# A change to a kernel

A Trainium2 kernel in raw Bass. Each change is traced through the code before it is run; then its result is given, and at the end why.

## The inputs

From the reference program:

~~~python
D_MODEL = 1024
BATCH = 1
SEQ = 256
DEPTH = 2
DEC_BATCH = 8
DEC_SEQ = 4
PAST_LEN = 256
PAGE_SIZE = 128
N_A_LAYERS = DEPTH // 2
N_B_LAYERS = DEPTH - N_A_LAYERS
GDN_DK = 128
GDN_DV = 128
GDN_HEADS = D_MODEL // GDN_DK
GDN_QK = GDN_HEADS * GDN_DK
GDN_VW = GDN_HEADS * GDN_DV
GDN_CONV_CH = 2 * GDN_QK + GDN_VW
GDN_IN = GDN_CONV_CH + GDN_VW + 2 * GDN_HEADS
CONV_W = 4
GDN_CHUNK = 64
DIFF_HEADS = 8
DIFF_DH = D_MODEL // (2 * DIFF_HEADS)
ROPE_THETA = 10000.0
Q_BLOCK = 128
N_GROUPS = 4
EXP_PER_GROUP = 8
N_EXPERTS = N_GROUPS * EXP_PER_GROUP
D_FF_EXPERT = 512
TOP_K = 2
MOE_BLOCK = 128
EPS = 1e-6
kernel_name = 'yoco_gdn_diffattn_hmoe_step'
F32 = jnp.float32
~~~

The reference program's inputs, by name, type and shape:

~~~text
x_prompt: float32 [1, 256, 1024]
x_sample: float32 [8, 4, 1024]
state_delta: float32 [1, 8, 8, 128, 128]
state_conv: float32 [1, 8, 3, 3072]
cache_k: float32 [20, 128, 8, 128]
cache_v: float32 [20, 128, 8, 128]
page_table: int32 [8, 2]
norm_a: float32 [1, 1024]
w_in_a: float32 [1, 1024, 4112]
conv_w_a: float32 [1, 4, 3072]
a_log: float32 [1, 8]
dt_bias: float32 [1, 8]
onorm_a: float32 [1, 128]
w_out_a: float32 [1, 1024, 1024]
kv_norm: float32 [1024]
w_kv: float32 [1024, 2048]
norm_b: float32 [1, 1024]
w_q_b: float32 [1, 1024, 1024]
lam_b: float32 [1, 4, 64]
subln_b: float32 [1, 128]
w_out_b: float32 [1, 1024, 1024]
norm_m: float32 [2, 1024]
w_rg: float32 [2, 1024, 4]
b_rg: float32 [2, 4]
w_re: float32 [2, 1024, 32]
b_re: float32 [2, 32]
w_gate_e: float32 [2, 32, 1024, 512]
w_up_e: float32 [2, 32, 1024, 512]
w_down_e: float32 [2, 32, 512, 1024]
final_norm: float32 [1024]
~~~

## The kernel

This version passes the check below. Parts that the changes do not touch are left out, as marked.

~~~python
import math
from contextlib import ExitStack
import numpy as np
import concourse.bass as bass
from concourse import mybir
F32 = mybir.dt.float32
U32 = mybir.dt.uint32
I32 = mybir.dt.int32
ACT = mybir.ActivationFunctionType
ALU = mybir.AluOpType
AX = mybir.AxisListType
D_MODEL = 1024
SEQ = 256
DEC_BATCH = 8
DEC_SEQ = 4
PAST_LEN = 256
# ... lines 17 to 24 left out
DH = 64
N_GROUPS = 4
EXP_PER_GROUP = 8
N_EXPERTS = 32
# ... lines 29 to 32 left out
T_DEC = DEC_BATCH * DEC_SEQ
T_ALL = SEQ + T_DEC
TILE_ROWS = [128, 128, T_DEC]
TOK_TILES = len(TILE_ROWS)
KT = D_MODEL // 128
# ... lines 38 to 72 left out
def gdn_constants():
# ... lines 74 to 88 left out
    lane, tok = p[:, None], np.arange(T_DEC)[None, :]
# ... lines 90 to 96 left out
def gdn_phase(nc, m):
    ctx, sems = ExitStack(), []
    with ctx:
# ... lines 100 to 106 left out
        resid, ident, ones = m["resid"], m["ident"], m["ones"]
# ... lines 108 to 137 left out
        w_out = m["ring"][2][:].rearrange("p a n -> p (a n)").rearrange("p (h n) -> p h n", h=H)
# ... lines 139 to 186 left out
        start, own = 0, {}
# ... lines 188 to 199 left out
        B = [ctx.enter_context(nc.psum_tensor(f"gdn_bank{i}", [128, 512], F32)) for i in range(8)]
# ... lines 201 to 246 left out
        def _(sp):
# ... lines 248 to 312 left out
            for p in range(PAIRS):
                if p == PAIRS - 1:
                    sp.wait_ge(s["proj"], 8 * PAIRS)
                    sp.dma_start(w_out[:, H - 2:], w_out_rows[:, H - 2:]).then_inc(s["wout_z_in"], 16)
# ... lines 317 to 325 left out
                if p == PAIRS - 2:
                    sp.wait_ge(s["proj"], 8 * PAIRS - 2)
                    sp.dma_start(w_out[:, 0:H - 2], w_out_rows[:, 0:H - 2]).then_inc(s["wout_in"], 16)
# ... lines 329 to 332 left out
                if p == PAIRS - 1:
# ... lines 334 to 340 left out
                    sp.wait_ge(s["kv_kept"], 18 * PAIRS)
# ... lines 342 to 354 left out
            sp.wait_ge(s["out_made"], 5)
# ... lines 356 to 358 left out
        def _(pool):
            P = nc.gpsimd
            for a in range(2):
                P.memset(cin[:, a, :, 0:CONV_W - 1], 0.0).then_inc(s["prior_kept"], 1)
            P.memset(ends[:], 0.0).then_inc(s["prior_kept"], 1)
            pool.wait_ge(s["prior_kept"], 3)
            pool.wait_ge(s["own_in"], 16)
            def tails(p):
                if p:
                    pool.wait_ge(s["ends_turned"], p)
                for a in range(2):
                    pool.wait_ge(s["proj_kept"], 12 * p + 6 * a + 6)
                    pool.wait_ge(s["rows_kept"], 2 * p + 2)
                    P.tensor_copy(ends[:, a, :, 0:3], cin[:, a, :, SEQ:SEQ + 3]).then_inc(s["ends_copied"], 1)
                    for j in range(3):
                        P.tensor_copy(ends[:, a, j, 3:27].rearrange("p (b c) -> p b c", c=3), dec_cols(a, j)[:, :, DEC_SEQ:]).then_inc(s["ends_copied"], 1)
            def decay(p, a):
# ... lines 376 to 380 left out
                P.tensor_tensor(Sn[:, a], Sd[:, a], eLast[:, 2:, 2 * p + a:2 * p + a + 1].broadcast_to([128, DEC_BATCH, DK]), ALU.mult).then_inc(s["Sn_decayed"], 1)
# ... lines 382 to 397 left out
        def _(act):
# ... lines 399 to 404 left out
            for t in range(NT):
# ... lines 406 to 409 left out
                A.activation(sq[0:r, :], resid[0:r, t, :], ACT.Square, accum_out=ss[0:r, t:t + 1]).then_inc(s["squares"], 1)
            act.wait_ge(s["squares"], NT + 1)
            A.activation(ss[:, :], ss[:, :], ACT.Sqrt, scale=1.0 / D_MODEL, bias=small[:, 0:1]).then_inc(s["roots"], 1)
# ... lines 413 to 442 left out
            def logs(p):
                for a in range(2):
                    act.wait_ge(s["sums2"], 2 * p + a + 1)
                    A.activation(rn[:, a, :], sum_bank(p, a)[:, 0:T_ALL], ACT.Ln, bias=small[:, 0:1]).then_inc(s["logs2"], 1)
# ... lines 447 to 455 left out
            def head_logs(p):
                for a in range(2):
# ... lines 458 to 460 left out
                    A.activation(osum[:, a, :], YB[a][:, 0:T_ALL], ACT.Ln, scale=1.0 / DK, bias=small[:, 1:2]).then_inc(s["olog"], 1)
            def roots(p):
                act.wait_ge(s["logs2"], 2 * p + 2)
                for a in range(2):
                    A.activation(rn[:, a], rn[:, a], ACT.Exp, scale=-0.5).then_inc(s["roots2"], 1)
            def head_roots(p):
                act.wait_ge(s["olog"], 2 * p + 2)
                A.activation(osum[:], osum[:], ACT.Exp, scale=-0.5).then_inc(s["oroot"], 1)
            def decays(p):
                for a in range(2):
                    act.wait_ge(s["D_in"], 2 * p + a + 1)
                    A.activation(D[:, a, 0:256], D[:, a, 0:256], ACT.Exp).then_inc(s["D_made"], 1)
                    A.activation(D[0:T_DEC, a, 256:], D[0:T_DEC, a, 256:], ACT.Exp).then_inc(s["D_made"], 1)
                for a in range(2):
# ... lines 475 to 478 left out
                    A.activation(eGB[:, a, :], rows_b[:, 0, a, :], ACT.Exp).then_inc(s["eGB_made"], 1)
            def turned(p):
                for a in range(2):
# ... lines 482 to 485 left out
                    for t in range(2):
                        kt, vt = YB[a][:, 256 * t:256 * t + 128], YB[a][:, 256 * t + 128:256 * t + 256]
                        A.activation(vb[:, a, t, :], vt, ACT.Copy, scale=beta[:, t, h:h + 1]).then_inc(s["kv_kept"], 1)
                        A.activation(kg[:, a, t, :], kt, ACT.Copy, scale=beG[:, t, h:h + 1]).then_inc(s["kv_kept"], 1)
                        A.activation(kd[:, a, t, :], kt, ACT.Copy, scale=eL[:, t, h:h + 1]).then_inc(s["kv_kept"], 1)
                act.wait_ge(s["kv_T"], 3 * p + 3)
                for a in range(2):
                    h = 2 * p + a
                    kt, vt = CB[0][0:T_DEC, 256 * a:256 * a + 128], CB[0][0:T_DEC, 256 * a + 128:256 * a + 256]
                    for dst, src, by in ((vb, vt, beta), (kg, kt, beG)):
                        A.activation(dst[0:T_DEC, a, 2, :], src, ACT.Copy, scale=by[0:T_DEC, 2, h:h + 1]).then_inc(s["kv_kept"], 1)
                    if h == 0:
                        act.wait_ge(s["eLr_made"], 1)
                    A.activation(kd[:, a, 2, :], CB[0][:, 256 * a:256 * a + 128], ACT.Copy, scale=eLr[:, h:h + 1]).then_inc(s["kv_kept"], 1)
# ... lines 500 to 513 left out
            A.activation(gt[:], gt[:], ACT.Exp).then_inc(s["exp_out"], 1)
            A.activation(beta[:], beta[:], ACT.Exp).then_inc(s["exp_out"], 1)
            A.activation(ab_bias[:, 0, :], ab_bias[:, 0, :], ACT.Exp).then_inc(s["exp_out"], 1)
# ... lines 517 to 522 left out
            A.activation(eG[:], G[:], ACT.Exp).then_inc(s["decays_out"], 1)
            A.activation(eL[:], eL[:], ACT.Exp).then_inc(s["decays_out"], 1)
            A.activation(eLast[:], eLast[:], ACT.Exp).then_inc(s["decays_out"], 1)
# ... lines 526 to 575 left out
        def _(dve):
            V = nc.vector
            n_links = [0]
            def link(ins):
                n_links[0] += 1
                ins.then_inc(s["v"], 1)
                dve.wait_ge(s["v"], n_links[0])
# ... lines 583 to 599 left out
            for t in range(NT):
                r = rows[t]
                V.tensor_scalar(rdiag[0:r, at[t]], ident[0:r, 0:r], ss[0:r, t:t + 1], None, ALU.mult).then_inc(s["diag_made"], 1)
# ... lines 603 to 855 left out
            for n, i in enumerate(OUT_ORDER):
                t, j = divmod(i, 2)
                dve.wait_ge(s["out_made"], n + 1)
                if t < 2:
                    half = resid[:, t, 512 * j:512 * j + 512]
                    V.tensor_tensor(half, half, (YB[0], YB[1], CB[0], PB[1])[i][:, :], ALU.add).then_inc(s["out_kept"], 1)
                else:
                    for c in range(4):
                        cols = resid[0:T_DEC, 2, 256 * c:256 * c + 256]
                        V.tensor_tensor(cols, cols, PB[0][32 * c:32 * c + 32, 0:256], ALU.add).then_inc(s["out_kept"], 1)
            dve.wait_ge(s["out_kept"], 8)
        @block.tensor
        def _(pe):
# ... lines 869 to 931 left out
            def sample_states(p):
                pe.wait_ge(s["uB_made"], 2 * p + 2)
                pe.wait_ge(s["kv_kept"], 18 * p + 18)
# ... lines 935 to 941 left out
            def out_part(i, heads, bank, first, final):
                t, j = divmod(i, 2)
                for n, h in enumerate(heads):
                    if t < 2:
                        last = T.matmul(bank[:, :], ozT[:, h, at[t]], w_out[:, h, 512 * j:512 * j + 512], start=(first and n == 0), stop=(final and n == len(heads) - 1))
                    else:
                        for c in range(4):
                            last = T.matmul(bank[32 * c:32 * c + 32, 0:256], ozT[:, h, at[2]], w_out[:, h, 256 * c:256 * c + 256], start=(first and n == 0), stop=(final and n == len(heads) - 1),
                                            tile_position=(0, 32 * c))
# ... lines 951 to 961 left out
            def chain(p):
# ... lines 963 to 993 left out
                for n in range(1, LEVELS):
                    for a in range(2):
                        pe.wait_ge(s["T_kept"], T_after(p, n - 1, a))
                        if n == 1:
                            pe.wait_ge(s["kv_kept"], 18 * p + 6 * a + 6)
# ... lines 999 to 1012 left out
                    if not more:
                        i, half = divmod(n - 1, 2)
                        if n == 1:
                            pe.wait_ge(s["oz_made"], PAIRS - 2)
                            pe.wait_ge(s["wout_in"], 16)
# ... lines 1018 to 1025 left out
                    for a in range(2):
                        pe.wait_ge(s["Y_kept"], 14 * p + (2 * a + 2 if n == 1 else 4 + 2 * (n - 2) + a + 1))
                        if n == 1 and a == 0:
                            pe.wait_ge(s["kv_kept"], 18 * p + 18)
# ... lines 1030 to 1052 left out
                for a in range(2):
                    pe.wait_ge(s["W_kept"], 2 * p + a + 1)
                    for b in range(DEC_BATCH):
                        w, g = divmod(b, 4)
                        last = T.matmul(NB[a][32 * g:32 * g + 32, 128 * w:128 * w + 128], WQ[:, a, 2 * SEQ + 32 * w:2 * SEQ + 32 * w + 32], Sd[:, a, b, :], start=True, stop=True, tile_position=(0, 32 * g))
# ... lines 1058 to 1064 left out
                for a in range(2):
# ... lines 1066 to 1069 left out
                    for g in range(4):
                        T.matmul(YB[a][32 * g:32 * g + 32, 256:384], TU2[:, a, 1, :], vb[0:T_DEC, a, 2, :], start=True, stop=False, tile_position=(0, 32 * g))
# ... lines 1072 to 1122 left out
            for t in range(NT):
                r = rows[t]
                last = T.transpose(YB[0][0:2 * H, at[t]], gb[0:r, t].rearrange("p x h -> p (x h)"), ident[0:r, 0:r])
# ... lines 1126 to 1139 left out
            for i in OUT_ORDER:
# ... lines 1141 to 1143 left out
                out_part(i, range(H - 2, H), bank, i < 3, True).then_inc(s["out_made"], 1)
            for _ in range(4):
                T.matmul(CB[1][:, 0:128], ident[:, :], ones[:, :], start=True, stop=True)
# ... lines 1147 to 1153 left out
def attn_constants():
    c = {}
    half = DH // 2
    p = np.arange(128)
    pos = np.stack([p, 128 + p, PAST_LEN + p % DEC_SEQ], 1).astype(np.float32)
# ... lines 1159 to 1167 left out
    pair = np.arange(DEC_BATCH // 2)
    seen = (kb[None, None, :] == 2 * pair[None, :, None] + rb[:, None, None]) & (kq[None, None, :] <= rq[:, None, None])
    c["new_keys"] = np.where(seen, 0.0, -FAR)
# ... lines 1171 to 1176 left out
def attn_phase(nc, m):
    ctx, sems = ExitStack(), []
    with ctx:
# ... lines 1180 to 1185 left out
        at = [slice(128 * t, 128 * t + rows[t]) for t in range(NT)]
        resid, ident, ones = m["resid"], m["ident"], m["ones"]
        ss = sb("ss", [128, NT])
        rstd = sb("rstd", [128, NT])
        cosr = sb("cosr", [128, NT, DH // 2])
        sinr = sb("sinr", [128, NT, DH // 2])
# ... lines 1192 to 1199 left out
        Pu = sb("P", [128, 2, SCORES * 2])
        aTu = sb("aT", [128, 2, 3, 128])
        mxu = sb("mx", [128, 2, 4])
        smu = sb("sm", [128, H, 2, 2])
# ... lines 1204 to 1206 left out
        P = sb("sP", [128, T_ALL])
        aT = sb("saT", [128, 3, 64])
        mx = sb("smx", [128, 2])
        sm = sb("ssm", [128, 2])
# ... lines 1211 to 1214 left out
        XK = sb("XK", [128, 2, KT, T_ALL])
# ... lines 1216 to 1221 left out
        QB = flat[1][:, 0:2048].rearrange("p (b h r) -> p b h r", b=DEC_BATCH, h=H)
        w_out = flat[2].rearrange("p (h n) -> p h n", h=H)
        sq = Pu[:].rearrange("p u n -> p (u n)")[:, 0:1024]
        BB = [ctx.enter_context(nc.psum_tensor(f"at_pair{i}", [128, 2, 512], F32)) for i in range(2)]
        B = [BB[0][:, 0, :], BB[0][:, 1, :], BB[1][:, 0, :], BB[1][:, 1, :]]
        STEPS = DEC_BATCH // 2
        assert STEPS == H // 2
        B += [ctx.enter_context(nc.psum_tensor(f"at_bank{i}", [128, 512], F32)) for i in range(4, 8)]
        s = {n: sem(n) for n in (
            "squares roots inverse turns_made xT_made xT_kept lam_in lam_out kv_made kv_kept rotated q_rotated stored "
            "dT_made dT_kept QB_clear QB_made K0_in K1_in V_in KT_made KTd_kept KTa_kept S_made S_kept S_exp a_made aT_made aT_kept od_made od_kept "
            "rows_kept od_T od_sq od_sum od_log od_root od_done qk_T qkT_kept sc_made sc_kept sc_exp pa_made paT_made paT_kept o_made o_kept on_sq on_floor on_log on_root on_made onT_made onT_kept "
            "wout_in out_made out_kept v").split()}
        slot_in = m["attn_w"]
        outs = [(m["k_prompt"][0].rearrange("l h e -> l (h e)"), m["k_sample"].rearrange("b l h e -> (b l) (h e)")),
                (m["v_prompt"][0].rearrange("l h e -> l (h e)"), m["v_sample"].rearrange("b l h e -> (b l) (h e)"))]
        caches = [m["cache_k"].rearrange("n s h e -> s n (h e)"), m["cache_v"].rearrange("n s h e -> s n (h e)")]
        kbanks, vbanks, qbanks, few = (B[5], B[6]), (B[7], B[2]), (B[1], B[0]), B[3]
        turned_keys, S_bank, V_bank = (B[4], B[5]), B[6], B[7]
        out_banks = (B[5], B[4], B[6], B[7])
        few_out = B[3]
        turned_out = {(0, 0): B[4], (1, 0): B[5], (0, 1): B[0], (1, 1): B[2]}
        EARLY = H // 2
        block = ctx.enter_context(nc.Block())
        @block.sync
        def _(sp):
# ... lines 1248 to 1257 left out
            def rows_out(j):
                for t in range(NT):
                    dst = outs[j][0][at[t], :] if t < 2 else outs[j][1]
                    sp.dma_start(dst, kvq[j][0:rows[t], t, :]).then_inc(s["stored"], 16)
            sp.wait_ge(m["attn_in"], 16 * 5)
            sp.wait_ge(s["kv_made"], 7)
            keys(0, 0)
            keys(0, 1)
# ... lines 1266 to 1271 stand in the diff
            for pair in range(1, STEPS):
                if pair < STEPS - 1:
                    sp.wait_ge(s["KT_made"], 8 * pair + 4)
                    keys(pair + 1, 0)
                sp.wait_ge(s["od_made"], pair)
                values(pair)
# ... lines 1278 to 1288 stand in the diff
            m["prefetch"](sp, 1, (0, 2))
            sp.wait_ge(s["od_made"], STEPS)
            m["prefetch"](sp, 1, (1,))
            sp.wait_ge(s["stored"], 16 * 2 * NT)
            sp.wait_ge(s["od_done"], 1)
            sp.wait_ge(s["onT_kept"], 4)
            m["prefetch"](sp, 1, (6, 7, 8))
        @block.gpsimd
        def _(pool):
            pool.wait_ge(s["kv_made"], 7)
            nc.gpsimd.memset(QB[:, :, :, :], 0.0).then_inc(s["QB_clear"], 1)
        @block.scalar
        def _(act):
            A = nc.scalar
            act.wait_ge(s["squares"], 1)
            for t in range(NT):
                r = rows[t]
                A.activation(sq[0:r, :], resid[0:r, t, :], ACT.Square, accum_out=ss[0:r, t:t + 1]).then_inc(s["squares"], 1)
                act.wait_ge(s["squares"], t + 2)
            A.activation(rstd[:, :], ss[:, :], ACT.Sqrt, scale=1.0 / D_MODEL, bias=m["eps"][:, 0:1]).then_inc(s["roots"], 1)
            A.preload_act_table_set("natural_log_exp_and_others")
            act.wait_ge(s["lam_in"], 1)
            A.activation(lam[:, 0:2], lam[:, 0:2], ACT.Exp).then_inc(s["lam_out"], 1)
            act.wait_ge(s["inverse"], 1)
            def v_kept(half, t, made):
                act.wait_ge(s["kv_made"], made)
                src = vbanks[t] if t < 2 else few
                A.activation(v_t[0:rows[t], t, 512 * half:512 * half + 512], src[0:rows[t], :], ACT.Copy, scale=rstd[0:rows[t], t:t + 1]).then_inc(s["kv_kept"], 1)
# ... lines 1317 to 1321 left out
            A.copy(qTd[:, :, :], B[4][:, 0:256].rearrange("p (h r) -> p h r", h=H)).then_inc(s["dT_kept"], 1)
            for b in range(2):
                A.copy(XK[:, b, :, PAST_LEN:], B[4][:, 256:512].rearrange("p (h r) -> p h r", h=H)).then_inc(s["dT_kept"], 1)
            v_kept(1, 0, 13)
            v_kept(1, 1, 14)
            def keys_kept(pair, b, j):
                act.wait_ge(s["KT_made"], 8 * pair + 4 * b + j + 1)
                if pair and b == 0 and j == 1:
                    act.wait_ge(s["S_made"], pair)
# ... lines 1331 to 1337 stand in the diff
                A.copy(qkT[:, u, 1, :], BB[u][:, 0, 256:512]).then_inc(s["qkT_kept"], 1)
            def head_exp(i, u):
                act.wait_ge(s["sc_kept"], 2 * i + u + 1)
                for t in range(2):
                    for c in range(2):
                        lo = SCORES * c + 128 * t
                        n = 128 * (t + 1)
                        A.activation(Pu[:, u, lo:lo + n], Pu[:, u, lo:lo + n], ACT.Exp, bias=mxu[:, u, 2 * t + c:2 * t + c + 1],
                                     scale=DH ** -0.5, accum_out=smu[:, 2 * i + u, t, c:c + 1]).then_inc(s["sc_exp"], 1)
# ... lines 1347 to 1349 left out
            def head_out(i, u):
# ... lines 1351 to 1354 left out
                for t in range(2):
                    A.activation(o_junk[:, t, :], V_bank[:, 256 * u + 128 * t:256 * u + 128 * t + 128], ACT.Square, accum_out=o_ss[:, t, h:h + 1]).then_inc(s["on_sq"], 1)
                A.copy(o_t[:, 0:2, 128 * h:128 * h + 128], V_bank[:, 256 * u:256 * u + 256].rearrange("p (t e) -> p t e", t=2)).then_inc(s["o_kept"], 1)
            def rows_turned(t, j):
                act.wait_ge(s["onT_made"], 2 * j + t + 1)
                A.activation(oT[:, 4 * j:4 * j + 4, at[t]], turned_out[t, j][:, :].rearrange("p (h r) -> p h r", h=4), ACT.Copy, scale=subln[:, 0:1]).then_inc(s["onT_kept"], 1)
# ... lines 1361 to 1366 left out
            for i in range(STEPS):
# ... lines 1368 to 1373 left out
                if i == 2:
                    act.wait_ge(s["on_floor"], 1)
                    A.activation(o_ss[:, :, 0:EARLY], o_ss[:, :, 0:EARLY], ACT.Ln, scale=1.0 / DK).then_inc(s["on_log"], 1)
                    act.wait_ge(s["on_log"], 1)
                    A.activation(o_ss[:, :, 0:EARLY], o_ss[:, :, 0:EARLY], ACT.Exp, scale=-0.5).then_inc(s["on_root"], 1)
# ... lines 1379 to 1390 left out
                else:
                    act.wait_ge(s["od_sum"], 1)
                    A.activation(rot[:, 0:256], S_bank[:, 0:256], ACT.Ln, scale=1.0 / DK, bias=m["eps"][:, 0:1]).then_inc(s["od_log"], 1)
                    act.wait_ge(s["od_log"], 1)
                    A.activation(rot[:, 0:256], rot[:, 0:256], ACT.Exp, scale=-0.5).then_inc(s["od_root"], 1)
# ... lines 1396 to 1398 left out
            A.activation(o_ss[:, :, EARLY:], o_ss[:, :, EARLY:], ACT.Ln, scale=1.0 / DK).then_inc(s["on_log"], 1)
            act.wait_ge(s["on_log"], 2)
            A.activation(o_ss[:, :, EARLY:], o_ss[:, :, EARLY:], ACT.Exp, scale=-0.5).then_inc(s["on_root"], 1)
# ... lines 1402 to 1404 left out
        def _(dve):
            V = nc.vector
            st = {"n": 0}
            def link(ins):
                st["n"] += 1
                ins.then_inc(s["v"], 1)
                dve.wait_ge(s["v"], st["n"])
            V.memset(ss[:], 1.0).then_inc(s["squares"], 1)
            dve.wait_ge(m["attn_in"], 16 * 5)
            for x in range(2):
                for t in range(NT):
                    for j in range(2 if t < 2 else 1):
                        dve.wait_ge(s["xT_made"], 2 * t + j + 1)
                        w = 4 if t < 2 else KT
                        V.tensor_tensor(XK[:, x, 4 * j:4 * j + w, at[t]], B[2 * t + j][:, 0:w * rows[t]].rearrange("p (k r) -> p k r", k=w),
                                        gains[:, x, 4 * j:4 * j + w].unsqueeze(2).broadcast_to([128, w, rows[t]]), ALU.mult).then_inc(s["xT_kept"], 1)
            for j in range(2):
                link(V.tensor_tensor(lam_in[:, 2 * j, :], lam_in[:, 2 * j, :], lam_in[:, 2 * j + 1, :], ALU.mult))
                ins = V.tensor_reduce(lam[:, j:j + 1], lam_in[:, 2 * j, :], AX.X, ALU.add)
# ... lines 1424 to 1427 left out
            for a, b in ((cosr, m["cos"]), (sinr, m["sin"])):
                V.tensor_tensor(a[:], b, rstd[:, :].unsqueeze(2).broadcast_to([128, NT, DH // 2]), ALU.mult).then_inc(s["turns_made"], 1)
# ... lines 1430 to 1435 left out
            def rotate(half, dst, bank, t, lane):
                r = rows[t]
                G = 512 // DH
                x = bank[lane:lane + r, :].rearrange("p (g a d) -> p g a d", g=G, a=2)
                c, sn = (a[0:r, t, :].unsqueeze(1).broadcast_to([r, G, DH // 2]) for a in (cosr, sinr))
# ... lines 1441 to 1450 left out
            def tiles_rotated(dst, banks, done, before, made):
                for t in range(2):
                    dve.wait_ge(s["kv_made"], made + t)
# ... lines 1454 to 1457 left out
            dve.wait_ge(s["kv_made"], 7)
# ... lines 1459 to 1463 left out
            dve.wait_ge(s["kv_made"], 10)
# ... lines 1465 to 1470 left out
            dve.wait_ge(s["QB_clear"], 1)
            for c in range(2):
                for h in range(H):
                    V.tensor_copy(QB[64 * c:64 * c + 64, :, h, 16 * c + 4 * (h % 4):16 * c + 4 * (h % 4) + 4],
                                  qTd[64 * c:64 * c + 64, h, :].rearrange("p (b q) -> p b q", q=DEC_SEQ)).then_inc(s["QB_made"], 1)
            def keys_kept(pair, b, j):
                dve.wait_ge(s["KT_made"], 8 * pair + 4 * b + j + 1)
                if pair and b == 0 and j == 0:
                    dve.wait_ge(s["S_made"], pair)
# ... lines 1480 to 1490 stand in the diff
                link(V.reciprocal(sm[:, 1:2], sm[:, 0:1]))
                V.tensor_scalar(few_halves[:, :], m["halves"][:, :], sm[:, 1:2], coef[:, 0:1], ALU.mult, ALU.mult).then_inc(s["a_made"], 1)
            def sample_turned(pair):
                dve.wait_ge(s["aT_made"], pair + 1)
                if pair:
                    dve.wait_ge(s["od_made"], pair)
                V.tensor_copy(aT[:, 0:2, :], S_bank[:, 288:416].rearrange("p (i r) -> p i r", i=2)).then_inc(s["aT_kept"], 1)
                V.tensor_copy(aT[0:T_DEC, 2, :], S_bank[0:T_DEC, 416:480]).then_inc(s["aT_kept"], 1)
            def sample_rows(pair):
                dve.wait_ge(s["od_made"], pair + 1)
                V.tensor_copy(rot[:, :], V_bank[:, :]).then_inc(s["rows_kept"], 1)
            def sample_out(pair):
                dve.wait_ge(s["od_T"], pair + 1)
                for b in range(2):
                    for f in range(2):
                        base, lo = 64 * b + 48 * f + 12, 16 * (b * f)
                        own = S_bank[:, lo:lo + 496].rearrange("p (j r) -> p j r", j=4)[:, :, base - lo:base - lo + DEC_SEQ]
                        first = 8 * pair + (SEQ + DEC_SEQ * b)
                        V.tensor_copy(oT[:, 4 * f:4 * f + 4, first:first + DEC_SEQ], own).then_inc(s["od_kept"], 1)
            def scores(i, u):
# ... lines 1511 to 1515 left out
                V.tensor_reduce(mxu[:, u, 0:2], v[:, :, 0:128], AX.X, ALU.max)
                link(V.tensor_reduce(mxu[:, u, 2:4], v[:, :, 128:384], AX.X, ALU.max))
                V.tensor_scalar(mxu[:, u, :], mxu[:, u, :], -(DH ** -0.5), None, ALU.mult).then_inc(s["sc_kept"], 1)
# ... lines 1519 to 1527 left out
            def floors(j):
                own = slice(EARLY * j, EARLY * j + EARLY)
                first = smu[:, own, :, 0].rearrange("p h t -> p t h")
                link(V.scalar_tensor_tensor(floor[:, :, own], first, EPS * DK, first, ALU.mult, ALU.mult))
            def floored(j):
                own = slice(EARLY * j, EARLY * j + EARLY)
                dve.wait_ge(s["on_sq"], 2 * EARLY * (j + 1))
                V.tensor_tensor(o_ss[:, :, own], o_ss[:, :, own], floor[:, :, own], ALU.add).then_inc(s["on_floor"], 1)
            def heads_normed(j):
                dve.wait_ge(s["o_kept"], EARLY * (j + 1))
                dve.wait_ge(s["on_root"], j + 1)
                for t in range(2):
                    v = o_t[:, t, 512 * j:512 * j + 512].rearrange("p (h e) -> p h e", h=EARLY)
                    V.tensor_tensor(v, v, o_ss[:, t, EARLY * j:EARLY * j + EARLY].unsqueeze(2).broadcast_to([128, EARLY, 128]), ALU.mult).then_inc(s["on_made"], 1)
# ... lines 1542 to 1576 left out
            dve.wait_ge(s["out_made"], 1)
            for g in range(4):
                V.tensor_tensor(resid[0:T_DEC, 2, 256 * g:256 * g + 256], resid[0:T_DEC, 2, 256 * g:256 * g + 256], few_out[32 * g:32 * g + 32, 0:256], ALU.add).then_inc(s["out_kept"], 1)
            for t in range(2):
                for j in range(2):
                    dve.wait_ge(s["out_made"], 2 * t + j + 2)
                    V.tensor_tensor(resid[:, t, 512 * j:512 * j + 512], resid[:, t, 512 * j:512 * j + 512], out_banks[2 * t + j][:, :], ALU.add).then_inc(s["out_kept"], 1)
            dve.wait_ge(s["out_kept"], 8)
        @block.tensor
        def _(pe):
            T = nc.tensor
            for t in range(NT):
                xv = resid[0:rows[t], t, :].rearrange("p (c k) -> p k c", k=KT)
                for k in range(KT):
                    bank, col = (B[2 * t + k // 4], 128 * (k % 4)) if t < 2 else (B[4], T_DEC * k)
                    last = T.transpose(bank[:, col:col + rows[t]], xv[:, k, :], ident[0:rows[t], 0:rows[t]])
                    if k % 4 == 3 and t < 2 or k == KT - 1:
                        last.then_inc(s["xT_made"], 1)
            def project(half, j):
                pe.wait_ge(slot_in[3 * half + j], 16)
                for t in range(2):
                    if half:
                        pe.wait_ge((s["rotated"], s["kv_kept"], s["q_rotated"])[j], t + 1)
# ... lines 1600 to 1602 left out
                    for k in range(KT):
                        last = T.matmul(bank[:, :], XK[:, 0 if j < 2 else 1, k, at[t]], wslot[3 * half + j][:, k, :], start=(k == 0), stop=(k == KT - 1))
                    last.then_inc(s["kv_made"], 1)
            def project_samples(half):
                for j in range(3):
                    pe.wait_ge(slot_in[3 * half + j], 16)
                if half:
                    pe.wait_ge(s["rotated"], 3)
                    pe.wait_ge(s["q_rotated"], 3)
                    pe.wait_ge(s["kv_kept"], 3)
                for k in range(KT):
                    for lane, j in ((0, 1), (32, 0), (64, 2)):
                        last = T.matmul(few[lane:lane + T_DEC, :], XK[:, 0 if j < 2 else 1, k, at[2]], wslot[3 * half + j][:, k, :], start=(k == 0), stop=(k == KT - 1),
                                        tile_position=(0, lane))
                last.then_inc(s["kv_made"], 1)
# ... lines 1618 to 1625 left out
            for col, src in ((0, q_t), (256, k_t)):
                for h in range(H):
                    last = T.transpose(B[4][:, col + 32 * h:col + 32 * h + 32], src[0:T_DEC, 2, 128 * h:128 * h + 128], ident[0:T_DEC, 0:T_DEC])
            last.then_inc(s["dT_made"], 1)
            project(1, 1)
            def keep_busy(bank, col, count):
                for _ in range(count):
                    T.matmul(bank[:, col:col + 128], ident[:, :], ones[:, :], start=True, stop=True)
            def turn_keys(pair, b, j):
# ... lines 1635 to 1637 left out
                for h in range(2):
                    for i in range(N_PAGES):
                        last = T.transpose(turned_keys[j % 2][:, 256 * h + 128 * i:256 * h + 128 * i + 128],
                                           Kc[:, b, i, 128 * (2 * j + h):128 * (2 * j + h) + 128], ident[:, :])
                last.then_inc(s["KT_made"], 1)
            def sample_scores(pair):
                pe.wait_ge(s["KTd_kept"], 4 * pair + 4)
                pe.wait_ge(s["KTa_kept"], 4 * pair + 4)
                if pair:
                    pe.wait_ge(s["od_kept"], 4 * pair)
                else:
                    pe.wait_ge(s["QB_made"], 2 * H)
                for h in range(4):
# ... lines 1651 to 1659 stand in the diff
                T.matmul(S_bank[:, 352:416], P[:, 128:256], few_halves[:, :], start=True, stop=True)
                T.matmul(S_bank[0:T_DEC, 416:480], P[:, 256:T_ALL], few_halves[:, :], start=True, stop=True).then_inc(s["aT_made"], 1)
            def sample_values(pair):
                pe.wait_ge(s["aT_kept"], 2 * pair + 2)
                pe.wait_ge(s["V_in"], 64 * pair + 64)
                if pair:
                    pe.wait_ge(s["o_kept"], 2 * pair)
                for i in range(N_PAGES + 1):
                    for b in range(2):
                        for f in range(2):
                            lane, e = 64 * b + 32 * f, slice(512 * f, 512 * f + 512)
                            values = Vc[:, b, i, e] if i < N_PAGES else v_t[0:T_DEC, 2, e]
                            weights = aT[:, i, 32 * b:32 * b + 32] if i < N_PAGES else aT[0:T_DEC, 2, 32 * b:32 * b + 32]
                            last = T.matmul(V_bank[lane:lane + 32, :], weights, values, start=(i == 0), stop=(i == N_PAGES), tile_position=(0, lane))
                last.then_inc(s["od_made"], 1)
            def sample_out(pair):
                pe.wait_ge(s["rows_kept"], pair + 1)
                for j in range(4):
                    last = T.transpose(S_bank[:, 128 * j:128 * j + 128], rot[:, 128 * j:128 * j + 128], ident[:, :])
                last.then_inc(s["od_T"], 1)
            def turn(i, u):
# ... lines 1681 to 1683 left out
                for j, src in enumerate((q_t, k_t)):
                    for t in range(2):
                        last = T.transpose(BB[u][:, 0, 256 * j + 128 * t:256 * j + 128 * t + 128], src[:, t, 128 * h:128 * h + 128], ident[:, :])
                last.then_inc(s["qk_T"], 1)
            def scores(i, u):
# ... lines 1689 to 1692 left out
                for t in range(2):
                    for c in range(2):
                        lane = slice(64 * c, 64 * c + 64)
                        last = T.matmul(BB[u][:, c, 128 * t:128 * t + 128 * (t + 1)], qkT[lane, u, 0, 128 * t:128 * t + 128], qkT[lane, u, 1, 0:128 * (t + 1)],
                                        start=True, stop=True)
                last.then_inc(s["sc_made"], 1)
            def weights_turned(i, u):
                pe.wait_ge(s["pa_made"], 2 * i + u + 1)
                for j, lo in enumerate((0, 128, 256)):
                    last = T.transpose(BB[u][:, 1, 128 * j:128 * j + 128], Pu[:, u, lo:lo + 128], ident[:, :])
                last.then_inc(s["paT_made"], 1)
            def head_out(i, u):
                h = 2 * i + u
                pe.wait_ge(s["paT_kept"], h + 1)
                e, c = slice(128 * h, 128 * h + 128), 256 * u
# ... lines 1708 to 1710 left out
            def turn_out(t, j):
                pe.wait_ge(s["on_made"], 2 * j + t + 1)
                for h in range(4):
                    last = T.transpose(turned_out[t, j][:, 128 * h:128 * h + 128], o_t[:, t, 128 * (4 * j + h):128 * (4 * j + h) + 128], ident[:, :])
                last.then_inc(s["onT_made"], 1)
            def out_part(t, j, heads):
                for h in heads:
                    last = T.matmul(out_banks[2 * t + j][:, :], oT[:, h, at[t]], w_out[:, h, 512 * j:512 * j + 512], start=(h == 0), stop=(h == H - 1))
# ... lines 1719 to 1727 left out
            pe.wait_ge(s["kv_kept"], 6)
# ... lines 1729 to 1731 left out
            for i in range(STEPS):
# ... lines 1733 to 1752 left out
                else:
                    pe.wait_ge(s["wout_in"], 16)
# ... lines 1755 to 1760 left out
                        out_part(0, 0, (2, 3))
                if more:
                    for j in range(2):
                        turn_keys(i + 1, 1, j)
                sample_out(i)
                if more:
                    for j in range(2, 4):
                        turn_keys(i + 1, 1, j)
                if not more:
# ... lines 1770 to 1775 stand in the diff
            pe.wait_ge(s["od_done"], 1)
            for h in range(H):
                for g in range(4):
                    last = T.matmul(few_out[32 * g:32 * g + 32, 0:256], oT[:, h, at[2]], w_out[:, h, 256 * g:256 * g + 256], start=(h == 0), stop=(h == H - 1),
                                    tile_position=(0, 32 * g))
            last.then_inc(s["out_made"], 1)
            for t in range(2):
                turn_out(t, 1)
            pe.wait_ge(s["onT_kept"], 3)
            for j in range(2):
                out_part(0, j, range(EARLY, H)).then_inc(s["out_made"], 1)
            pe.wait_ge(s["onT_kept"], 4)
            for j in range(2):
                out_part(1, j, range(H)).then_inc(s["out_made"], 1)
# ... lines 1790 to 1792 left out
def moe_phase(nc, m, layer):
    ctx, sems = ExitStack(), []
    with ctx:
# ... lines 1796 to 1803 left out
        at = [slice(128 * t, 128 * t + rows[t]) for t in range(NT)]
        resid, ident, ones = m["resid"], m["ident"], m["ones"]
# ... lines 1806 to 1826 left out
        lane = sb("lane", [128, NT, N_EXPERTS])
# ... lines 1828 to 1889 left out
        s = {n: sem(n) for n in (
# ... lines 1891 to 1893 left out
            "sum_made summed over_done reloaded gate_half up_half y_half").split()}
        if layer == LAYERS - 1:
            s.update({n: sem(n) for n in "fin_cleared gain_in half_squares means fin_roots fin_inverse fin_normed few_gained few_normed stored".split()})
# ... lines 1897 to 1993 left out
        def _(pool):
            P = nc.gpsimd
            pool.wait_ge(m["router_in"][layer], 16 * 5)
            P.tensor_tensor(w_router[:, :, :], w_router[:, :, :], norm_T[:, :].unsqueeze(2).broadcast_to([128, KT, N_GROUPS + N_EXPERTS]), ALU.mult).then_inc(s["folded"], 1)
            pool.wait_ge(s["folded"], 1)
            pool.wait_ge(s["squares"], 2)
            P.memset(xn[2][32:64, :], 0.0).then_inc(s["tail_cleared"], 1)
            pool.wait_ge(s["tail_cleared"], 1)
            P.memset(xn[2][64:128, :], 0.0).then_inc(s["tail_cleared"], 1)
# ... lines 2003 to 2005 left out
            P.memset(xg, 0.0).then_inc(s["cleared"], 1)
            pool.wait_ge(s["cleared"], 1)
            pool.wait_ge(s["table_ready"], 1)
            def gather(n, row):
                if not isinstance(n, int) or n > 1:
                    pool.wait_ge(s["gathered"], n * 16 - 16)
                P.tensor_copy(rows_in[:, :], row).then_inc(s["in_copied"], 1)
# ... lines 2013 to 2027 left out
            if layer == LAYERS - 1:
# ... lines 2029 to 2031 left out
                P.tensor_tensor(fin_few, resid[0:T_DEC, 2, :], fin_gain[0:T_DEC, :], ALU.mult).then_inc(s["few_gained"], 1)
        @block.scalar
        def _(act):
            A = nc.scalar
            act.wait_ge(s["ss_cleared"], 1)
            for t in range(NT):
# ... lines 2038 to 2040 left out
                A.activation(xn[1 + t % 2][0:r, :], resid[0:r, t, :], ACT.Square, accum_out=ss[0:r, t:t + 1]).then_inc(s["squares"], 1)
            act.wait_ge(s["squares"], NT)
            A.activation(rstd[:, :], ss[:, :], ACT.Sqrt, scale=1.0 / D_MODEL, bias=m["eps"][:, 0:1]).then_inc(s["roots"], 1)
            act.wait_ge(s["inverse"], 1)
            for t in NORM_ORDER:
# ... lines 2046 to 2048 left out
                A.activation(by_tile(xn[t][0:r, :]), strided(resid[0:r, t, :]), ACT.Copy, scale=rstd[0:r, t:t + 1]).then_inc(s["normed"], 1)
            act.wait_ge(s["gdiff"], 1)
            A.activation(gexp[:], gexp[:], ACT.Exp).then_inc(s["gexped"], 1)
            act.wait_ge(s["tdiff"], 1)
            A.activation(ratio[:], ratio[:], ACT.Exp).then_inc(s["texped"], 1)
# ... lines 2054 to 2091 left out
            if layer == LAYERS - 1:
                A.activation(fin_early[:, :], m["eps"][:, 0:1], ACT.Sqrt)
                act.wait_ge(s["fin_cleared"], 1)
                for i, (h, t, added) in enumerate(((0, 0, 1), (0, 1, 2), (0, 2, 4), (1, 2, 6), (1, 0, 7), (1, 1, 8))):
                    r = rows[t]
                    act.wait_ge(s["summed"], 8 * LAST + added)
                    A.activation(slots[0:r, 8, 512 * i:512 * i + 512], resid[0:r, t, 512 * h:512 * h + 512], ACT.Square, accum_out=fin_ss[0:r, h, t:t + 1]).then_inc(s["half_squares"], 1)
                act.wait_ge(s["means"], 1)
                A.activation(fin_rstd[:, :], fin_mean[:, :], ACT.Sqrt, scale=1.0 / D_MODEL, bias=m["eps"][:, 0:1]).then_inc(s["fin_roots"], 1)
                act.wait_ge(s["fin_inverse"], 1)
                act.wait_ge(s["few_gained"], 1)
                A.activation(fin_few, fin_few, ACT.Copy, scale=fin_rstd[0:T_DEC, 2:3]).then_inc(s["few_normed"], 1)
# ... lines 2104 to 2109 left out
            def link(ins):
                n[0] += 1
                ins.then_inc(s["v"], 1)
                dve.wait_ge(s["v"], n[0])
# ... lines 2114 to 2322 left out
        def _(pe):
# ... lines 2324 to 2403 left out
            def combine(g, i, banks):
# ... lines 2405 to 2407 left out
                else:
                    for q in range(4):
                        last = T.matmul(banks[i][32 * q:32 * q + 32, 0:256], selT[:, at[2]], y_sb[:, 256 * q:256 * q + 256], start=True, stop=True,
                                        tile_position=(0, 32 * q))
# ... lines 2412 to 2503 left out
            for i in range(6):
# ... lines 2505 to 2509 left out
                else:
                    for q in range(2 * h, 2 * h + 2):
                        last = T.matmul(ps_sum_last[i][32 * q:32 * q + 32, 0:256], selT[:, at[2]], y_sb[:, 256 * q:256 * q + 256], start=True, stop=True,
                                        tile_position=(0, 32 * q))
# ... lines 2514 to 2534 left out
def decoder_step(nc, m, shapes):
    m["xn_dram"] = nc.dram_tensor("xn_rows", (T_ALL, D_MODEL), F32, kind="Internal").ap()
    m["decay_rows"] = nc.dram_tensor("decay_rows", (2, HEADS, T_ALL), F32, kind="Internal").ap()
    with ExitStack() as ctx:
# ... lines 2539 to 2597 left out
        def attn_inputs(eng):
# ... lines 2599 to 2601 left out
            eng.dma_start(m["lam_in"].rearrange("p a d -> p (a d)"), m["lam_b"].rearrange("a l d -> a (l d)").broadcast_to([128, 4 * DH])).then_inc(done, 16)
# ... lines 2603 to 2641 left out
~~~

## The check

Each version is built for the chip and then run in the instruction-level simulator with its race detector on. The run must end, and the outputs must be finite and agree with the reference within bounds. A version can fail by a data race, a semaphore race, a deadlock, NaN or inf, wrong values, a read of memory that it has not written, or a refusal by the build. The simulator fills memory that was never written with NaN and refuses most reads of bytes that still belong to an earlier tile.

## Change 1, to the kernel above

~~~diff
--- before.py
+++ after.py
@@ -1266,6 +1266,8 @@
             values(0)
             sp.wait_ge(s["rotated"], 6)
             rows_out(0)
+            sp.wait_ge(s["kv_made"], 14)
+            sp.wait_ge(s["kv_kept"], 6)
             for b in range(2):
                 sp.wait_ge(s["KT_made"], 4 * b + 4)
                 keys(1, b)
@@ -1278,11 +1280,10 @@
                 if pair < STEPS - 1:
                     sp.wait_ge(s["KT_made"], 8 * pair + 8)
                     keys(pair + 1, 1)
-                if pair == 1:
-                    sp.wait_ge(s["kv_made"], 14)
-                    sp.dma_start(w_out, m["w_out_b"][0].rearrange("(h p) n -> p h n", p=128)).then_inc(s["wout_in"], 16)
-                    sp.wait_ge(s["kv_kept"], 6)
-                    rows_out(1)
+                if pair > 1:
+                    own = slice(EARLY * (pair - 2), EARLY * (pair - 1))
+                    sp.dma_start(w_out[:, own, :], m["w_out_b"][0].rearrange("(h p) n -> p h n", p=128)[:, own, :]).then_inc(s["wout_in"], 16)
+            rows_out(1)
             m["prefetch"](sp, 1, (3,))
             sp.wait_ge(s["S_made"], STEPS)
             m["router_inputs"](sp, 1)
@@ -1331,7 +1332,9 @@
                 A.copy(XK[:, b, 2 * j:2 * j + 2, 0:PAST_LEN], turned_keys[1][:, :].rearrange("p (h r) -> p h r", h=2)).then_inc(s["KTa_kept"], 1)
             def sample_exp(pair):
                 act.wait_ge(s["S_kept"], pair + 1)
-                A.activation(P[:, :], P[:, :], ACT.Exp, bias=mx[:, 1:2], scale=DH ** -0.5, accum_out=sm[:, 0:1]).then_inc(s["S_exp"], 1)
+                if pair:
+                    act.wait_ge(s["aT_made"], pair)
+                A.activation(P[:, :], S_bank[:, 0:T_ALL], ACT.Exp, bias=mx[:, 1:2], scale=DH ** -0.5, accum_out=sm[:, 0:1]).then_inc(s["S_exp"], 1)
             def turned(i, u):
                 act.wait_ge(s["qk_T"], 2 * i + u + 1)
                 A.copy(qkT[:, u, 0, :], BB[u][:, 0, 0:256]).then_inc(s["qkT_kept"], 1)
@@ -1480,11 +1483,7 @@
                 V.tensor_copy(XK[:, b, 2 * j:2 * j + 2, 0:PAST_LEN], turned_keys[0][:, :].rearrange("p (h r) -> p h r", h=2)).then_inc(s["KTd_kept"], 1)
             def sample_scores(pair):
                 dve.wait_ge(s["S_made"], pair + 1)
-                if pair:
-                    dve.wait_ge(s["aT_made"], pair)
-                V.tensor_copy(P[:, 0:PAST_LEN], S_bank[:, 0:PAST_LEN])
-                link(V.tensor_tensor(P[:, PAST_LEN:T_ALL], S_bank[:, PAST_LEN:T_ALL], m["new_keys"][:, pair, :], ALU.add))
-                link(V.tensor_reduce(mx[:, 0:1], P[:, :], AX.X, ALU.max))
+                link(V.tensor_reduce(mx[:, 0:1], S_bank[:, 0:T_ALL], AX.X, ALU.max))
                 V.tensor_scalar(mx[:, 1:2], mx[:, 0:1], -(DH ** -0.5), None, ALU.mult).then_inc(s["S_kept"], 1)
             def sample_weights(pair):
                 dve.wait_ge(s["S_exp"], pair + 1)
@@ -1651,9 +1650,9 @@
                     for b in range(2):
                         for f in range(2):
                             lane = 64 * b + 32 * f
-                            last = T.matmul(S_bank[lane:lane + 32, 0:T_ALL], QB[:, 2 * pair + b, 4 * f + h, :], XK[:, b, 4 * f + h, :],
-                                            start=(h == 0), stop=(h == 3), tile_position=(0, lane))
-                last.then_inc(s["S_made"], 1)
+                            T.matmul(S_bank[lane:lane + 32, 0:T_ALL], QB[:, 2 * pair + b, 4 * f + h, :], XK[:, b, 4 * f + h, :],
+                                            start=(h == 0), stop=False, tile_position=(0, lane))
+                T.matmul(S_bank[:, PAST_LEN:T_ALL], ident[:, :], m["new_keys"][:, pair, :], start=False, stop=True).then_inc(s["S_made"], 1)
             def sample_turned(pair):
                 pe.wait_ge(s["a_made"], pair + 1)
                 T.matmul(S_bank[:, 288:352], P[:, 0:128], few_halves[:, :], start=True, stop=True)
@@ -1770,6 +1769,7 @@
                     out_part(0, 1, (0,))
                 for u in range(2):
                     head_out(i, u)
+            pe.wait_ge(s["wout_in"], 32)
             pe.wait_ge(s["od_sq"], 1)
             T.matmul(S_bank[:, 0:256], ones[:, :], rot2[:, 0:256], start=True, stop=True).then_inc(s["od_sum"], 1)
             out_part(0, 1, (1, 2, 3))
~~~

### Trace

1. The diff in order.
 - SP before `keys(1, b)`: waits `kv_made` 14 and `kv_kept` 6 are added.
 - SP pair loop: the single `w_out` load at pair 1 becomes two half loads at pairs 2 and 3, both on `wout_in`. `rows_out(1)` moves behind the loop.
 - ACT `sample_exp`: the source becomes `S_bank[:, 0:T_ALL]`, and a wait `aT_made >= pair` is added.
 - DVE `sample_scores`: the copy and mask add into `P` go, with their `aT_made` wait. The maximum reads `S_bank` (B[6]).
 - PE `sample_scores`: the lane matmuls carry `stop=False`. An identity matmul adds `m["new_keys"]` to columns 256:288.
 - PE tail: a wait `wout_in >= 32` is added after the last step.

2. Do the early SP waits close a cycle? Before them SP has issued `keys(0, 0)`, `keys(0, 1)` and `values(0)`, and has already waited for `rotated >= 6`. `kv_made` 14 comes from the second projections, which wait on `slot_in`, `rotated`, `q_rotated` and `kv_kept`. ACT produces the last `kv_kept` with `v_kept(1, 1, 14)`, printed ahead of its `keys_kept`. None of these printed waits needs `keys(1, b)`. PE itself has `pe.wait_ge(s["kv_kept"], 6)` ahead of its step loop. No cycle appears.

3. May `w_out` be overwritten at pair 2? It lies in `flat[2]`, weight-slot memory. `kv_made >= 14` covers the projection matmuls that read the slots, and SP has taken that wait before any pair. The load is later than before. `rows_out(1)` only reads `v_t`, which PE still reads in each `sample_values`, and the final `stored >= 16 * 2 * NT` still counts 6 DMAs, 96. Both points hold.

4. Slices of the half loads: `STEPS` is 4 and `EARLY` is 4. Pair 1 loads nothing. Pair 2 takes `slice(0, 4)`, pair 3 takes `slice(4, 8)`. Each side is [128, 4, 1024]. All eight heads are covered once, and the total of `wout_in` is 32. The new final wait is reachable.

5. The mask on PE. `ident` is [128, 128] and `new_keys[:, pair, :]` is [128, 32], so the output is [128, 32] at columns 256:288, one bank. For h = 0 each lane starts with `start=True` over its own 32-partition quadrant, so 0:288 has its written bits set in all four quadrants. The identity matmul has `start=False` and adds. PE matmuls complete in program order, so the add is last and its `S_made` increment covers the lane matmuls. Does `stop=False` on columns 0:256 leave them unreadable? The Trainium skill, PSUM page, says `last_mm` behaves the same as flag 0 and that hardware allows a synchronised read of a partial sum; the identity matmul behind the lane matmuls also carries `stop=True`. The values are ready.

6. Who writes `new_keys` before the PE read? Before, DVE read it without a wait inside the function, after its own `attn_in >= 16 * 5`. PE now waits for `KTd_kept >= 4`, increments DVE makes after that `attn_in` wait, so PE inherits the five loads. Which load carries `new_keys` is in left-out lines. Nothing printed points to a later producer. The mask values are 0 and -`FAR`, multiplied by 1 or 0, and give the same sum as the DVE add up to fp32 rounding.

7. `S_bank` lives longer: can PE overwrite it between `S_made` and the exp? `sample_turned` on PE waits `a_made`, which DVE makes after `S_exp`. `sample_scores(pair)` waits `od_kept >= 4 * pair`, and `sample_out(pair)` waits `rows_kept >= pair + 1`, which lies behind `od_made`, `aT_kept` and `aT_made`. `keep_busy` takes a bank argument, but its calls are left out. For DVE against ACT, the maximum is linked before `S_kept`, and ACT reads only after `S_kept`. DVE's next `S_bank` read in `sample_turned` follows `aT_made`. No printed access collides.

8. WAR on `P`: ACT for pair 1 waits `aT_made >= 1`, which the third PE matmul reading `P` increments, for pair 3 `aT_made >= 3`. At pair 0 the exp writes all 288 columns, so nothing unwritten is read. `few_halves` was also protected by the removed DVE wait. `sample_weights(pair)` waits `S_exp >= pair + 1`, and ACT reached that only past `aT_made >= pair`, so PE's earlier reads are done. `mx[:, 1:2]` of pair 1 is written after DVE has passed `S_exp >= 1`. These are ordered. ACT may read fp32 PSUM, and both read operands are legal.

9. Now `wout_in`. Increments: DMA X (heads 0 to 3) at pair 2, after `od_made >= 2`. DMA Y (heads 4 to 7) at pair 3, after `KT_made >= 28`, `od_made >= 3` and `values(3)`, its increments on the same semaphore. Waits: PE `pe.wait_ge(s["wout_in"], 16)` in the step loop, then `out_part(0, 0, (2, 3))` and `out_part(0, 1, (0,))`, and later 32. Is X known to be complete when Y is issued?

10. SP has no wait on `wout_in` between X and Y. `od_made >= 3` concerns `V_in` and PE matmuls, not X. Does the shared SP queue order the completions? The Trainium skill, DMA page, says completion is not FIFO per issuing engine, that each participating engine posts its own +1, and that two DMAs in flight sharing one semaphore can let a wait for 16 pass before the first has landed. So 16 may be, for example, 12 from X and 4 from Y.

11. Could PE's wait for 16 be ordered before Y instead? The parts behind it use normed heads 0 to 3, whose root ACT makes at `i == 2`, and the printed `else` belongs with the last-step code near `not more`. The exact condition is left out, but placing it at `i == 3` fits both. `od_made >= 3` comes from `sample_values(2)`, which is `i == 2`. SP may therefore issue Y before PE reaches the wait. Had the wait stood ahead of `sample_values(2)`, SP's `od_made >= 3` would depend on PE having passed it; at `i == 3` it does not. The suspicion stands: different increments can meet this wait, and head 0 to 3 weights are not proved landed.

12. Contrast with `V_in`: `64 * pair + 64` is the full total, and `values(pair + 1)` is issued only behind `od_made`, which PE produces after passing that wait. The GDN phase puts its two `w_out` parts on `wout_in` and `wout_z_in`. The added wait for 32 protects heads 4 to 7 and the later parts only, not the reads before it.

13. Weighing: the score path holds on every printed line, with `keep_busy` and the `new_keys` load unseen. The one fault found is the intermediate count 16 on a semaphore shared by two unordered DMAs. The same gap makes the early `w_out` reads a data race in principle, but the wait itself is met first. The forecast is a semaphore race on `wout_in`.

Verdict before the run: it fails with a semaphore race (chance of passing: 10 in 100).

### Result

The version failed with a semaphore race.

~~~text
SemaphoreRace: PE (I-8128) waits for semaphore $204 at_wout_in >= 16, which can be met by SP (I-6677) (incremented it to 16) and also by SP (I-6735) (incremented it to 32): on hardware the wait may pass after either.
~~~

## Trying a fix

Step 10 found this fault. PE's `wout_in >= 16` at I-8128 may count increments of SP's I-6677 (heads 0 to 3, to 16) or I-6735 (heads 4 to 7, to 32). A repair must order the second load after the first has landed; no added semaphore is needed.

~~~diff
--- before.py
+++ after.py
@@ -1282,4 +1282,6 @@
                     keys(pair + 1, 1)
                 if pair > 1:
+                    if pair > 2:
+                        sp.wait_ge(s["wout_in"], 16)
                     own = slice(EARLY * (pair - 2), EARLY * (pair - 1))
                     sp.dma_start(w_out[:, own, :], m["w_out_b"][0].rearrange("(h p) n -> p h n", p=128)[:, own, :]).then_inc(s["wout_in"], 16)
~~~

At pair 3 SP holds the second load until all 16 increments of the first have arrived. Every later increment is then ordered after those that PE's wait for 16 counts, and the wait for 32 still takes the full total. No cycle arises, since the first load is already issued and needs nothing from PE. The remaining risk is a hidden fault in the score path, whose `keep_busy` calls are left out. A pass is likely. Chance of passing: 86 in 100.

The patched version passed the check.

The pass confirms that waiting for the first half's 16 increments removes the reported race; the patched version was not run on a chip. The patch cures the fault and keeps both half loads, but gives up any overlap between them. The try's "A repair must order the second load after the first has landed" is too strong: a second semaphore, or issuing the second half behind PE's wait for 16, would also do.

## Why change 1 failed

When DMA loads add 16 each to one semaphore, a wait for fewer than all of them is safe against an increment that it did not count only if that increment is ordered after the wait or after the increments that it counted. The second half's increments had neither order. The message bears this out, and the Trainium skill's DMA page gives the physical ground that step 10 cites. PE could multiply by stale words of heads 0 to 3; how often a chip would show it is not known. Before the change one load of 16 was all of `wout_in`.

The trace in hindsight. The forecast was right, by the real cause. Steps 9 and 10 decided it: two increments of 16 on one semaphore and no SP wait on that semaphore between.
Step 9 is false in "after `KT_made >= 28`": that wait stands under `if pair < STEPS - 1`, so at pair 3 it is skipped, and the last one, at pair 2, is 8 * 2 + 8 = 24. The finding does not depend on it.
Step 11 rested on left-out lines for the place of PE's wait and of `sample_values(2)`. The message settles that the second increment can meet the wait.
Step 6 left the load of `new_keys` open and step 7 the calls of `keep_busy`. The patched version keeps both score changes and passes, so the check objects to neither; that says nothing of a chip.

To carry over. When one DMA load is split into parts on the same semaphore, check every wait for less than the full total: unless the later part is issued only after that wait has passed, or after the earlier part has landed, give the part its own semaphore or raise the wait to the full total.
